# A change to a kernel

A Trainium2 kernel in Tile for eight cores. Each change is traced through the code before it is run; then its result is given, and at the end why.

## The inputs

From the reference program:

~~~python
D_MODEL = 2048
BATCH = 1
SEQ = 1024
DEPTH = 1
PE_DIM = 256
MIX_WIDTH = D_MODEL
ML_WIDTH = MIX_WIDTH // 2
ML_HEADS = 4
ML_DV = ML_WIDTH // ML_HEADS
ML_DQK = ML_DV // 2
ML_QK = ML_HEADS * ML_DQK
ML_CONV = 4
ML_CHUNK = 64
HG_WIDTH = MIX_WIDTH - ML_WIDTH
HG_EXPAND = 128
HG_HEADS = HG_WIDTH // HG_EXPAND
HG_DV = HG_WIDTH // HG_HEADS
HG_FDIM = HG_HEADS * HG_EXPAND
HG_CHUNK = 64
EPS = 1e-6
SPLIT_SIZES = (ML_QK, ML_QK, ML_WIDTH, ML_WIDTH, ML_WIDTH, ML_HEADS, ML_HEADS,
               HG_FDIM, HG_FDIM, HG_WIDTH, HG_WIDTH)
IN_COLS = sum(SPLIT_SIZES)
kernel_name = "hymba_mlstm_hgrn2_block"
_drawn_inputs = setup_float32
def setup_float32(seed: int = 0) -> dict:
    key = jax.random.key(0)
    ks = jax.random.split(key, 16)
    f32 = jnp.float32
    nrm = lambda k, shape, s: jax.random.normal(k, shape, f32) * s
    x = jax.random.normal(ks[0], (BATCH, SEQ, D_MODEL), f32)
    p = jax.random.normal(ks[1], (DEPTH, BATCH, SEQ, PE_DIM), f32)
    norm_w = 1.0 + nrm(ks[2], (DEPTH, D_MODEL), 0.05)
    w_in = nrm(ks[3], (DEPTH, D_MODEL, IN_COLS), D_MODEL ** -0.5)
    conv_w = nrm(ks[4], (DEPTH, ML_CONV, 2 * ML_QK), ML_CONV ** -0.5)
    conv_b = nrm(ks[5], (DEPTH, 2 * ML_QK), 0.02)
    ml_b_i = nrm(ks[6], (DEPTH, ML_HEADS), 0.1)
    ml_b_f = jnp.linspace(3.0, 6.0, ML_HEADS, dtype=f32)[None, :] + nrm(ks[7], (DEPTH, ML_HEADS), 0.1)
    ml_norm_w = 1.0 + nrm(ks[8], (DEPTH, ML_WIDTH), 0.05)
    hg_lb = nrm(ks[9], (DEPTH + 1, HG_FDIM), 0.1)
    hg_norm_w = 1.0 + nrm(ks[10], (DEPTH, HG_WIDTH), 0.05)
    w_out = nrm(ks[11], (DEPTH, MIX_WIDTH, D_MODEL), MIX_WIDTH ** -0.5)
    pe_norm_w = 1.0 + nrm(ks[12], (DEPTH, D_MODEL), 0.05)
    w_pg = nrm(ks[13], (DEPTH, D_MODEL, D_MODEL), D_MODEL ** -0.5)
    w_pe = nrm(ks[14], (DEPTH, PE_DIM, D_MODEL), PE_DIM ** -0.5)
    final_norm_w = 1.0 + nrm(ks[15], (D_MODEL,), 0.05)
    return {"x": x, "p": p, "norm_w": norm_w, "w_in": w_in, "conv_w": conv_w,
            "conv_b": conv_b, "ml_b_i": ml_b_i, "ml_b_f": ml_b_f, "ml_norm_w": ml_norm_w,
            "hg_lb": hg_lb, "hg_norm_w": hg_norm_w, "w_out": w_out, "pe_norm_w": pe_norm_w,
            "w_pg": w_pg, "w_pe": w_pe, "final_norm_w": final_norm_w}
def setup_float32(seed=0):
    import zlib
    import numpy as np
    out = dict(_drawn_inputs(seed))
    spreads = {}
    factors = {'conv_b': 8.0,
     'ml_b_i': 200.0,
     'ml_norm_w': 6.327,
     'hg_norm_w': 3.356,
     'pe_norm_w': 27.984}
    for name, (base, spread) in spreads.items():
        noise = np.random.default_rng([zlib.crc32(name.encode()), seed]).standard_normal(out[name].shape)
        drawn = base * np.exp(spread * noise) if base else spread * noise
        out[name] = __import__('jax').numpy.asarray(drawn.astype(out[name].dtype))
    for name, factor in factors.items():
        out[name] = (out[name] * factor).astype(out[name].dtype)
    return out
def setup_inputs():
    return {k: jnp.asarray(v).astype(jnp.bfloat16) for k, v in setup_float32(0).items()}
~~~

## The kernel

This version passes the check below.

~~~python
import contextlib
import math
import numpy as np
import ml_dtypes
import concourse.bass as bass
import concourse.tile as tile
from concourse import mybir
from concourse.libnrt import PhysicalAddress, get_dma_mask_from_physical, logical_to_physical_core_id
BF = mybir.dt.bfloat16
F32 = mybir.dt.float32
I32 = mybir.dt.int32
AF = mybir.ActivationFunctionType
OP = mybir.AluOpType
ALL = [list(range(8))]
EPS = 1e-6
LNS = -0.5 * math.log(128.0)
NLV = 8
HALVES = [64, 32, 16, 8, 4, 2, 1]
CORE8 = ("core_a", "core_b", "hbm")
WPG_ORDER = [4, 5, 6, 7, 8, 9, 14, 15, 10, 11, 12, 13, 0, 1, 2, 3]
HEAD4 = ("core_a", "core_b")
def input_shard_spec():
    return {
        "ml_b_i": (None, HEAD4),
        "ml_b_f": (None, HEAD4),
        "ml_norm_w": (None, CORE8),
        "hg_lb": (None, CORE8),
        "hg_norm_w": (None, CORE8),
    }
def _consts():
    t = np.arange(128)
    wm = np.zeros((128, NLV, 128), np.float32)
    mk = np.zeros((128, NLV, 128), np.float32)
    for l, h in enumerate(HALVES):
        for q in range(128):
            mid = (q // (2 * h)) * 2 * h + h
            if q < mid:
                wm[q + 1:mid, l, q] = 1.0
                mk[q, l, mid:mid + h] = 1.0
            else:
                wm[mid:q + 1, l, q] = 1.0
    wm[:, 7, :] = (t[:, None] <= t[None, :])
    mk[:, 7, :] = np.eye(128)
    us = (t[:, None] > t[None, :]).astype(np.float32)
    ident = np.eye(128, dtype=np.float32)
    big = np.where(t[:, None] <= t[None, :], 0.0, 1e30).astype(np.float32)
    bfc = np.concatenate([wm.reshape(128, -1), mk.reshape(128, -1), us, ident, big], axis=1)
    comb = ((t[:, None] % 32) == (t[None, :] % 32)).astype(np.float32)
    comb64 = ((t[:, None] % 64) == (np.arange(64)[None, :])).astype(np.float32)
    fc = np.concatenate([ident, comb, comb64], axis=1).astype(np.float32)
    return bfc.astype(ml_dtypes.bfloat16), fc
def kernel(tc, ins, outs):
    from contextlib import ExitStack
    with ExitStack() as es:
        _kernel(tc, ins, outs, es)
def _kernel(tc, ins, outs, es):
    nc = tc.nc
    V, S, T, P, G = nc.vector, nc.scalar, nc.tensor, nc.sync, nc.gpsimd
    cp = es.enter_context(tc.sbuf_pool(name="cp", bufs=1))
    wp = es.enter_context(tc.sbuf_pool(name="wp", bufs=1))
    sb = es.enter_context(tc.sbuf_pool(name="sb", bufs=1))
    d2 = es.enter_context(tc.sbuf_pool(name="d2", bufs=2))
    fr = es.enter_context(tc.sbuf_pool(name="fr", bufs=3))
    bp = es.enter_context(tc.sbuf_pool(name="bp", bufs=7))
    pj = es.enter_context(tc.psum_pool(name="pj", bufs=2))
    wk = es.enter_context(tc.psum_pool(name="wk", bufs=3))
    ac = es.enter_context(tc.psum_pool(name="ac", bufs=1))
    es.enter_context(tc.manual_schedule(engines={mybir.EngineType.Activation, mybir.EngineType.Pool}))
    def pjt(name):
        return pj.tile([128, 512], F32, name=name, tag="pj")
    def wkt(name, dt=F32, n=512):
        return wk.tile([128, n], dt, name=name, tag="wk")
    def f5(name):
        return fr.tile([128, 512], F32, name=name, tag="f")
    def b5(name):
        return bp.tile([128, 512], BF, name=name, tag="b")
    tab = [None]
    def lnexp():
        if tab[0] != "ln":
            S.preload_act_table_set("natural_log_exp_and_others")
            tab[0] = "ln"
    def sigm(**kw):
        tab[0] = "sig"
        S.activation(func=AF.Sigmoid, **kw)
    xT = [wp.tile([128, 16, 512], BF, name=f"xT{w}", tag=f"xT{w}") for w in range(2)]
    def load_xT(w, q):
        P.dma_start_transpose(out=xT[w][:, 4 * q:4 * q + 4, :],
                              in_=ins["x"][0, 512 * w:512 * w + 512, 512 * q:512 * q + 512])
    load_xT(0, 0)
    pid_p = P.partition_id()
    for q in range(1, 4):
        load_xT(0, q)
    bfc, fcn = _consts()
    cb = cp.tile([128, bfc.shape[1]], BF, name="cb")
    cf = cp.tile([128, fcn.shape[1]], F32, name="cf")
    cb_d = nc.inline_tensor(bfc, name="cbd")
    cf_d = nc.inline_tensor(fcn, name="cfd")
    WM = cb[:, 0:1024]
    MK = cb[:, 1024:2048]
    US = cb[:, 2048:2176]
    IDB = cb[:, 2176:2304]
    IDF = cf[:, 0:128]
    COMB = cf[:, 128:256]
    COMB64 = cf[:, 256:320]
    BIG = cb[:, 2304:2432]
    S.dma_start(out=cb[:, 2048:2432], in_=cb_d[:, 2048:2432])
    NR = 39
    vr = cp.tile([NR, 128], BF, name="vr")
    G.dma_start(out=vr[0:16, :], in_=ins["norm_w"][0].rearrange("(k p) -> k p", p=128))
    pid_s = S.partition_id()
    wi = ins["w_in"][0].rearrange("(k p) c -> p k c", p=128)
    win = {n: wp.tile([128, 16, 136 if n == "v" else 128], BF, name="w_" + n, tag="w_" + n)
           for n in ("f", "hq", "i", "q", "v", "g", "o", "z")}
    def ldw(eng, pid, n):
        src = {"f": pid * 128 + 5128, "hq": pid * 128 + 4104, "i": pid * 128 + 6152, "g": pid * 128 + 7176,
               "v": pid * 128 + 1024, "o": pid * 128 + 2048, "z": pid * 128 + 3072,
               "q": (pid // 2) * 128 + (pid % 2) * 512}[n]
        eng.dma_start(out=win[n][:, :, 0:128], in_=wi[:, :, bass.ds(src, 128)])
    ldw(S, pid_s, "hq")
    pid_g = G.partition_id()
    S.dma_start(out=cf[:], in_=cf_d[:])
    xrow = sb.tile([128, 2, 1024], BF, name="xrow", tag="F")
    xr_d = ins["x"][0, 512:1024, :].rearrange("(r t) d -> t r d", r=8)[:, bass.ds(pid_p, 1), :].rearrange("t o d -> t (o d)")
    for h in range(2):
        P.dma_start(out=xrow[64 * h:64 * h + 64, 0, :], in_=xr_d[:, 1024 * h:1024 * h + 1024])
    P.dma_start(out=cb[:, 0:2048], in_=cb_d[:, 0:2048])
    ldw(P, pid_p, "q")
    ldw(P, pid_p, "v")
    P.dma_start(out=win["v"][:, :, 128:136], in_=wi[:, :, 4096:4104])
    ldw(P, pid_p, "g")
    lbr = fr.tile([128, 2, 128], BF, name="lbr", tag="f")
    G.dma_start(out=lbr[:], in_=ins["hg_lb"][:, :].partition_broadcast(128))
    G.dma_start(out=vr[16:32, :], in_=ins["pe_norm_w"][0].rearrange("(k p) -> k p", p=128))
    qc = (pid_g // 2) * 128 + (pid_g % 2) * 512
    G.dma_start(out=vr[32:36, :], in_=ins["conv_w"][0, :, bass.ds(qc, 128)])
    G.dma_start(out=vr[36:37, :], in_=ins["conv_b"][:, bass.ds(qc, 128)])
    G.dma_start(out=vr[37:38, :], in_=ins["ml_norm_w"][:, :])
    G.dma_start(out=vr[38:39, :], in_=ins["hg_norm_w"][:, :])
    gbb = cp.tile([128, 2], BF, name="gbb")
    G.dma_start(out=gbb[:, 0:1], in_=ins["ml_b_i"][0].partition_broadcast(128))
    G.dma_start(out=gbb[:, 1:2], in_=ins["ml_b_f"][0].partition_broadcast(128))
    gb = cp.tile([128, 2], F32, name="gb")
    G.tensor_copy(gb[:], gbb[:])
    pid_v = V.partition_id()
    ones_b = cp.tile([128, 128], BF, name="ones_b")
    V.memset(ones_b[:], 1.0)
    epsc = cp.tile([128, 1], F32, name="epsc")
    V.memset(epsc[:], EPS)
    mhalf = cp.tile([128, 1], F32, name="mhalf")
    V.memset(mhalf[:], -0.5)
    lns = cp.tile([128, 1], F32, name="lns")
    V.memset(lns[:], LNS)
    def rsqrt_dve(x, name):
        it = d2.tile([128, 1], I32, name=name + "_i", tag="rs_i")
        y = d2.tile([128, 1], F32, name=name + "_y", tag="rs_y")
        t = d2.tile([128, 1], F32, name=name + "_t", tag="rs_t")
        V.tensor_scalar(out=it[:], in0=x.bitcast(I32), scalar1=1, scalar2=None, op0=OP.arith_shift_right)
        V.tensor_scalar(out=y[:].bitcast(I32), in0=it[:], scalar1=-1.0, scalar2=float(0x5F3759DF),
                        op0=OP.mult, op1=OP.add)
        for _ in range(2):
            V.scalar_tensor_tensor(out=t[:], in0=y[:], scalar=x, in1=y[:], op0=OP.mult, op1=OP.mult)
            V.tensor_scalar(out=t[:], in0=t[:], scalar1=-0.5, scalar2=1.5, op0=OP.mult, op1=OP.add)
            V.tensor_tensor(out=y[:], in0=y[:], in1=t[:], op=OP.mult)
        return y
    lb = cp.tile([128, 128], F32, name="lb")
    oml = cp.tile([128, 128], F32, name="oml")
    def jkt(name):
        return sb.tile([128, 128], BF, name=name, tag="jk")
    lbd = fr.tile([128, 128], F32, name="lbd", tag="f")
    V.tensor_tensor(out=lbd[:], in0=lbr[:, 0, :], in1=lbr[:, 1, :], op=OP.subtract)
    warm = wkt("warm")
    def wake(n):
        for _ in range(n):
            T.matmul(warm[:], ones_b[:], ones_b[:].unsqueeze(1).to_broadcast([128, 4, 128]), start=True, stop=True)
    wake(9)
    vc = cp.tile([128, NR], F32, name="vc")
    vtp = wkt("vtp", BF, 1024)
    T.transpose(vtp[:, 0:16], vr[0:16, :], IDB[0:16, 0:16])
    V.tensor_copy(vc[:, 0:16], vtp[:, 0:16])
    wake(10)
    RC = cp.tile([128, 2, 4], F32, name="RC")
    RRt = [None, None]
    RR = [None, None]
    def r3(ap):
        return ap.rearrange("p (r t) -> p r t", r=8)
    stp = [None, None]
    def row_squares():
        stp[0] = wkt("stp0")
        for q in range(8):
            t2 = (fr if q >= 5 else d2).tile([128, 2, 512], BF, name=f"sq{q}", tag="f" if q >= 5 else "sq")
            S.activation(out=t2[:], in_=xT[0][:, 2 * q:2 * q + 2, :], func=AF.Square)
            t = [t2[:, 0, :], t2[:, 1, :]]
            for j in range(2):
                T.matmul(stp[0][:], ones_b[:], t[j], start=(q == 0 and j == 0), stop=(q == 7 and j == 1))
            for k in range(2 * q, 2 * q + 2):
                V.tensor_scalar(out=xT[0][:, k, :], in0=xT[0][:, k, :], scalar1=vc[:, k:k + 1], scalar2=None, op0=OP.mult)
            if q == 1:
                wake(8)
                sigm(out=lb[:], in_=lbd[:])
                sigm(out=oml[:], in_=lbd[:], scale=-1.0)
                lnexp()
            if q == 4:
                ldw(S, pid_s, "f")
                ldw(S, pid_s, "i")
    def columns(w):
        jk = jkt(f"rj{w}")
        for c in range(4):
            V.scalar_tensor_tensor(out=jk[:].rearrange("p (r t) -> p r t", r=2), in0=RR[w][:, 2 * c:2 * c + 2, :], scalar=1.0,
                                   in1=IDF.rearrange("p (r t) -> p r t", r=2),
                                   op0=OP.mult, op1=OP.mult, accum_out=RC[:, w, c:c + 1])
    def scale_x(w):
        if tab[0] != "sig":
            S.preload_act_table_set("sigmoid_and_others")
            tab[0] = "sig"
        for k in range(12):
            S.activation(out=xT[w][:, k, :], in_=xT[w][:, k, :], func=AF.Copy, scale=vc[:, k:k + 1])
        for k in range(12, 16):
            V.tensor_scalar(out=xT[w][:, k, :], in0=xT[w][:, k, :], scalar1=vc[:, k:k + 1], scalar2=None, op0=OP.mult)
    row_squares()
    rr0 = sb.tile([128, 512], F32, name="RR0", tag="RR")
    S.activation(out=rr0[:], in_=stp[0][:], func=AF.Ln, scale=1.0 / 2048, bias=epsc[:])
    S.activation(out=rr0[:], in_=rr0[:], func=AF.Exp, scale=-0.5)
    RR[0] = r3(rr0[:])
    columns(0)
    rs = cp.tile([128, 1], F32, name="rs")
    S.activation(out=xrow[:, 1, :], in_=xrow[:, 0, :], func=AF.Square, accum_out=rs[:])
    mine = cp.tile([128, 65], F32, name="mine")
    every = cp.tile([128, 8, 65], F32, name="every")
    RR[1] = every[:, :, 0:64]
    DG = cp.tile([128, 4, 128], BF, name="DG")
    qkp = cp.tile([128, 516], BF, name="qkp")
    V.memset(qkp[:, 0:4], 0.0)
    Sf = cp.tile([128, 128], F32, name="Sf")
    Cf = cp.tile([128, 256], F32, name="Cf")
    Am = cp.tile([128, 512], BF, name="Am")
    V.memset(Am[:], 0.0)
    MKI = MK.bitcast(mybir.dt.uint16).rearrange("p (l t) -> p l t", l=NLV)
    mub = cp.tile([128, 6], F32, name="mub")
    V.memset(mub[:], 0.0)
    vx = cp.tile([128, 2, 4, 256], BF, name="vx")
    st = [dict() for _ in range(2)]
    def t512(name, dt=F32, tag=None):
        return sb.tile([128, 512], dt, name=name, tag=tag or name)
    def proj_col(w, n, name):
        ps = pjt(name)
        for k in range(16):
            T.matmul(ps[:], win[n][:, k, 0:128], xT[w][:, k, :], start=(k == 0), stop=(k == 15))
        return ps
    def proj_tok(w, n, name):
        ps = pjt(name)
        for c in range(4):
            for k in range(15, -1, -1):
                T.matmul(ps[:, 128 * c:128 * c + 128], xT[w][:, k, 128 * c:128 * c + 128], win[n][:, k, :],
                         start=(k == 15), stop=(k == 0))
        return ps
    def proj_hg(w):
        d = st[w]
        ps = proj_col(w, "hq", f"phq{w}")
        d["hq"] = d2.tile([128, 512], BF, name=f"hq{w}", tag="hq")
        with tc.high_priority():
            V.tensor_tensor(out=r3(d["hq"][:]), in0=r3(ps[:]), in1=RR[w], op=OP.mult)
        ps = proj_tok(w, "f", f"pf{w}")
        d["sg"] = t512(f"sg{w}", tag="sg")
        for c in range(4):
            sigm(out=d["sg"][:, 128 * c:128 * c + 128], in_=ps[:, 128 * c:128 * c + 128], scale=RC[:, w, c:c + 1])
        ps = proj_tok(w, "i", f"pi{w}")
        with tc.high_priority():
            V.tensor_tensor(out=vx[:, w, :, 0:128], in0=ps[:].rearrange("p (c e) -> p c e", c=4),
                            in1=RC[:, w, :].unsqueeze(2).to_broadcast([128, 4, 128]), op=OP.mult)
    def proj_ml(w):
        d = st[w]
        ps = proj_col(w, "q", f"pqk{w}")
        with tc.high_priority():
            if w == 1:
                V.tensor_copy(qkp[:, 1:4], qkp[:, 513:516])
            V.tensor_tensor(out=r3(qkp[:, 4:516]), in0=r3(ps[:]), in1=RR[w], op=OP.mult)
        d["gt"] = sb.tile([128, 4, 2], F32, name=f"gt{w}", tag="gt")
        for h in range(2):
            ps = pjt(f"pv{w}{h}")
            p3 = ps[:, 0:272].rearrange("p (c e) -> p c e", c=2)
            for c in range(2):
                for k in range(16):
                    T.matmul(ps[:, 136 * c:136 * c + 136], xT[w][:, k, 256 * h + 128 * c:256 * h + 128 * c + 128],
                             win["v"][:, k, :], start=(k == 0), stop=(k == 15))
            rc = RC[:, w, 2 * h:2 * h + 2].unsqueeze(2)
            pg = p3[:, :, 128:136].rearrange("p c (g h) -> p c g h", g=2)[:, :, :, bass.ds(pid_v // 2, 1)]
            with tc.high_priority():
                V.tensor_tensor(out=vx[:, w, 2 * h:2 * h + 2, 128:256], in0=p3[:, :, 0:128],
                                in1=rc.to_broadcast([128, 2, 128]), op=OP.mult)
                V.tensor_tensor(out=d["gt"][:, 2 * h:2 * h + 2, :], in0=pg.rearrange("p c g o -> p c (g o)"),
                                in1=rc.to_broadcast([128, 2, 2]), op=OP.mult)
    def qk_act(w):
        d = st[w]
        cv = wkt(f"cv{w}")
        with tc.high_priority():
            for j in range(4):
                T.matmul(cv[:], DG[:, j, :], qkp[:, 1 + j:513 + j], start=(j == 0), stop=(j == 3))
        s_ = b5(f"sqk{w}")
        sigm(out=s_[:], in_=cv[:], bias=vc[:, 36:37])
        o = sb.tile([128, 512], BF, name=f"qk{w}", tag=f"qk{w}")
        with tc.high_priority():
            V.scalar_tensor_tensor(out=o[:], in0=cv[:], scalar=vc[:, 36:37], in1=s_[:], op0=OP.add, op1=OP.mult)
        both = sb.tile([128, 2, 512], BF, name=f"both{w}", tag="both")
        with tc.collective(replica_groups=ALL, shared_outs=[both[:]], sems=1, stream=f"qk{w}") as c_:
            for arm in tc.SwitchCoreId([mybir.EngineType.Pool], n=512):
                rank = arm.logical % 8
                chip = arm.logical - rank
                tot = 0
                for peer in (rank - rank % 2, rank - rank % 2 + 1):
                    dst = logical_to_physical_core_id(chip + peer, arm.node_id_4)
                    pa = PhysicalAddress.from_phys(dst, node_id=arm.node_id_4)
                    c_.remote_dma(both[:, rank % 2, :], o[:], remote_sem=c_.sems[0], pid=pa.pnc, routing_id=pa.rid,
                                  dma_engine_mask=get_dma_mask_from_physical(int(arm) % 128, dst))
                    mine_ = logical_to_physical_core_id(arm.logical, arm.node_id_4)
                    src = logical_to_physical_core_id(chip + peer, arm.node_id_4)
                    tot += bin(get_dma_mask_from_physical(src, mine_)).count("1")
                c_.wait_inc(c_.sems[0], tot, acquire=[both[:]])
        d["q"], d["k"] = both[:, 0, :], both[:, 1, :]
    def bc4(ap):
        return ap.unsqueeze(1).to_broadcast([128, 4, 128])
    def hgA(w):
        d = st[w]
        m1 = d["sg"]
        m13 = m1[:].rearrange("p (c e) -> p c e", c=4)
        V.tensor_tensor(out=m13, in0=m13, in1=bc4(oml[:]), op=OP.mult)
        V.tensor_tensor(out=m13, in0=m13, in1=bc4(lb[:]), op=OP.add)
        lnexp()
        lf = b5(f"lf{w}")
        S.activation(out=lf[:], in_=m1[:], func=AF.Ln)
        kt = b5(f"kt{w}")
        V.tensor_scalar(out=kt[:], in0=m1[:], scalar1=-1.0, scalar2=1.0, op0=OP.mult, op1=OP.add)
        tp = wkt(f"ktp{w}", BF, 512)
        for c in range(4):
            T.transpose(tp[:, 128 * c:128 * c + 128], kt[:, 128 * c:128 * c + 128], IDB)
        hk = b5(f"hk{w}")
        S.copy(out=hk[:], in_=tp[:])
        F = sb.tile([128, NLV, 512], BF, name=f"F{w}", tag="F")
        dec = sb.tile([128, 4], F32, name=f"dec{w}", tag="dec")
        tl = wkt(f"tl{w}")
        for c in range(4):
            cs = slice(128 * c, 128 * c + 128)
            for hf in range(2):
                ex = wkt(f"ex{w}{c}{hf}")
                T.matmul(ex[:], lf[:, cs], WM[:, 512 * hf:512 * hf + 512], start=True, stop=True)
                S.activation(out=F[:, 4 * hf:4 * hf + 4, cs], in_=ex[:].rearrange("p (l t) -> p l t", l=4), func=AF.Exp)
                if hf:
                    S.activation(out=dec[:, c:c + 1], in_=ex[:, 511:512], func=AF.Exp)
            if c == 0:
                T.matmul(tl[:], US, lf[:], start=True, stop=True)
                kd = b5(f"te{w}")
                S.activation(out=kd[:], in_=tl[:], func=AF.Exp)
                V.tensor_tensor(out=kd[:], in0=kt[:], in1=kd[:], op=OP.mult)
        for l, h in enumerate(HALVES):
            for side, src in ((0, hk), (1, d["hq"])):
                f4 = F[:, l, :].rearrange("p (b s h) -> p b s h", s=2, h=h)[:, :, side, :]
                s4 = src[:].rearrange("p (b s h) -> p b s h", s=2, h=h)[:, :, side, :]
                V.tensor_tensor(out=f4, in0=f4, in1=s4, op=OP.mult)
        V.tensor_tensor(out=F[:, 7, :], in0=F[:, 7, :], in1=d["hq"][:], op=OP.mult)
        A3 = Am[:].rearrange("p (c t) -> p c t", c=4)
        for l in range(NLV):
            g = wkt(f"g{w}{l}")
            g3 = g[:].rearrange("p (c t) -> p c t", c=4)
            for c in range(4):
                cs = slice(128 * c, 128 * c + 128)
                if l < 7:
                    T.matmul(g[:, cs], F[:, l, cs], F[:, l, cs], start=True, stop=True)
                else:
                    T.matmul(g[:, cs], hk[:, cs], d["hq"][:, cs], start=True, stop=True)
            if l == 0:
                V.tensor_copy(A3[0:64, :, 64:128], g3[0:64, :, 64:128])
            elif l == 1:
                for o in (0, 64):
                    V.tensor_copy(A3[o:o + 32, :, o + 32:o + 64], g3[o:o + 32, :, o + 32:o + 64])
            else:
                V.copy_predicated(A3, MKI[:, l, :].unsqueeze(1).to_broadcast([128, 4, 128]), g3)
        ho = ac.tile([128, 512], F32, name=f"ho{w}", tag="ho")
        for c in range(4):
            cs = slice(128 * c, 128 * c + 128)
            first = (w == 0 and c == 0)
            vh = vx[:, w, c, 0:128]
            T.matmul(ho[:, cs], vh, Am[:, cs], start=True, stop=first)
            if not first:
                T.matmul(ho[:, cs], st[0]["Sb"][:], F[:, 7, cs], start=False, stop=True)
            if not (w == 1 and c == 3):
                su = wkt(f"su{w}{c}")
                T.matmul(su[:, 0:128], kd[:, cs], vh, start=True, stop=True)
                if first:
                    V.tensor_copy(Sf[:], su[:, 0:128])
                else:
                    V.scalar_tensor_tensor(out=Sf[:], in0=Sf[:], scalar=dec[:, c:c + 1], in1=su[:, 0:128],
                                           op0=OP.mult, op1=OP.add)
                sbt = sb.tile([128, 128], BF, name=f"Sb{w}{c}", tag="Sb")
                V.tensor_copy(sbt[:], Sf[:])
                st[0]["Sb"] = sbt
        d["ho"] = ho
    def hgB(w):
        d = st[w]
        ho = d["ho"]
        h2 = b5(f"hsq{w}")
        S.activation(out=h2[:], in_=ho[:], func=AF.Square)
        ss = wkt(f"hss{w}")
        T.matmul(ss[:], ones_b[:], h2[:], start=True, stop=True)
        rr = f5(f"hrr{w}")
        lnexp()
        S.activation(out=rr[:], in_=ss[:], func=AF.Ln, scale=1.0 / 128, bias=epsc[:])
        S.activation(out=rr[:], in_=rr[:], func=AF.Exp, scale=-0.5)
        hn = t512(f"hn{w}", BF, tag="hn")
        V.tensor_tensor(out=hn[:], in0=ho[:], in1=rr[:], op=OP.mult)
        d["hn"] = hn
    def mlA(w):
        d = st[w]
        gt = d["gt"]
        gc = sb.tile([128, 8], F32, name=f"gc{w}", tag="gc")
        V.tensor_scalar(out=gc[:, 0:4], in0=gt[:, :, 0], scalar1=gb[:, 0:1], scalar2=None, op0=OP.add)
        fa = sb.tile([128, 4], F32, name=f"fa{w}", tag="fa")
        V.tensor_scalar(out=fa[:], in0=gt[:, :, 1], scalar1=gb[:, 1:2], scalar2=None, op0=OP.add)
        ab = sb.tile([128, 4], F32, name=f"ab{w}", tag="ab")
        lnexp()
        S.activation(out=ab[:], in_=fa[:], func=AF.Abs)
        S.activation(out=ab[:], in_=ab[:], func=AF.Exp, scale=-1.0)
        S.activation(out=ab[:], in_=ab[:], func=AF.Ln, bias=1.0)
        V.scalar_tensor_tensor(out=gc[:, 4:8], in0=fa[:], scalar=0.0, in1=ab[:], op0=OP.min, op1=OP.subtract)
        gh = sb.tile([128, 2, 8], BF, name=f"gh{w}", tag="gh")
        V.tensor_copy(gh[:, 0, :], gc[:])
        V.tensor_tensor(out=gh[:, 1, :], in0=gc[:], in1=gh[:, 0, :], op=OP.subtract)
        d["gc"] = gh
    def mlA2(w):
        d = st[w]
        gc = d["gc"]
        ip = wkt(f"ip{w}")
        lp = wkt(f"lp{w}")
        hp_ = tc.high_priority()
        hp_.__enter__()
        for tl_, o in ((lp, 4), (ip, 0)):
            for c in range(4):
                for j in range(2):
                    T.matmul(tl_[:, 128 * c:128 * c + 128], gc[:, j, o + c:o + c + 1].to_broadcast([128, 128]), IDB,
                             start=(j == 0), stop=(j == 1))
        br = f5(f"br{w}")
        V.tensor_tensor_scan(out=br[:], data0=lp[:], data1=cb[:, 0:512], initial=(0.0 if w == 0 else mub[:, 5:6]),
                             op0=OP.add, op1=OP.bypass)
        ar = f5(f"ar{w}")
        V.tensor_tensor(out=ar[:], in0=ip[:], in1=br[:], op=OP.subtract)
        mu = f5(f"mu{w}")
        if w == 1:
            V.tensor_copy(mub[:, 0:1], mub[:, 4:5])
        V.tensor_tensor_scan(out=mu[:], data0=ar[:], data1=ar[:], initial=mub[:, 0:1], op0=OP.max, op1=OP.max)
        V.tensor_copy(mub[:, 1:5], mu[:, 127:512:128])
        hp_.__exit__(None, None, None)
        V.tensor_copy(mub[:, 5:6], br[:, 511:512])
        acl = sb.tile([128, 4], F32, name=f"acl{w}", tag="acl")
        jk = jkt(f"jk{w}")
        for c in range(4):
            V.scalar_tensor_tensor(out=jk[:], in0=ar[:, 128 * c:128 * c + 128], scalar=1.0, in1=IDF,
                                   op0=OP.mult, op1=OP.mult, accum_out=acl[:, c:c + 1])
        ec = sb.tile([128, 8], F32, name=f"ec{w}", tag="ec")
        V.tensor_tensor(out=ec[:, 0:4], in0=acl[:], in1=mub[:, 1:5], op=OP.subtract)
        V.tensor_tensor(out=ec[:, 4:8], in0=mub[:, 0:4], in1=mub[:, 1:5], op=OP.subtract)
        S.activation(out=ec[:, 0:4], in_=ec[:, 0:4], func=AF.Exp, bias=lns[:])
        S.activation(out=ec[:, 4:8], in_=ec[:, 4:8], func=AF.Exp)
        kp = wkt(f"kp{w}", BF, 512)
        for c in range(4):
            T.transpose(kp[:, 128 * c:128 * c + 128], d["k"][:, 128 * c:128 * c + 128], IDB)
        kw = b5(f"kw{w}")
        for c in range(4):
            cs = slice(128 * c, 128 * c + 128)
            S.activation(out=kw[:, cs], in_=kp[:, cs], func=AF.Copy, scale=ec[:, c:c + 1])
        for c in range(4):
            cs = slice(128 * c, 128 * c + 128)
            V.scalar_tensor_tensor(out=ar[:, cs], in0=mu[:, cs], scalar=acl[:, c:c + 1], in1=BIG,
                                   op0=OP.subtract, op1=OP.max)
        db = b5(f"db{w}")
        S.activation(out=db[:], in_=ar[:], func=AF.Exp, scale=-1.0, bias=lns[:])
        qw = b5(f"wi{w}")
        for c in range(4):
            cs = slice(128 * c, 128 * c + 128)
            S.activation(out=qw[:, cs], in_=mu[:, cs], func=AF.Exp, scale=-1.0, bias=mub[:, c:c + 1])
        V.tensor_tensor(out=qw[:], in0=d["q"], in1=qw[:], op=OP.mult)
        V.tensor_tensor(out=br[:], in0=br[:], in1=mu[:], op=OP.add)
        V.tensor_scalar(out=br[:], in0=br[:], scalar1=-1.0, scalar2=40.0, op0=OP.mult, op1=OP.min)
        S.activation(out=br[:], in_=br[:], func=AF.Exp)
        sp = wkt(f"sp{w}")
        for c in range(4):
            cs = slice(128 * c, 128 * c + 128)
            T.matmul(sp[:, cs], d["k"][:, cs], d["q"][:, cs], start=True, stop=True)
        pm = b5(f"pm{w}")
        V.tensor_tensor(out=pm[:], in0=sp[:], in1=db[:], op=OP.mult)
        num = ac.tile([128, 512], F32, name=f"num{w}", tag="num")
        den = ac.tile([128, 512], F32, name=f"den{w}", tag="den")
        for c in range(4):
            cs = slice(128 * c, 128 * c + 128)
            first = (w == 0 and c == 0)
            T.matmul(num[:, cs], vx[:, w, c, 128:256], pm[:, cs], start=True, stop=first)
            T.matmul(den[:, cs], ones_b[:], pm[:, cs], start=True, stop=first)
            if not first:
                T.matmul(num[:, cs], st[0]["Cb"][:, 0:128], qw[:, cs], start=False, stop=True)
                T.matmul(den[:, cs], st[0]["Cb"][:, 128:256], qw[:, cs], start=False, stop=True)
            if not (w == 1 and c == 3):
                cu = wkt(f"cu{w}{c}")
                T.matmul(cu[:, 0:128], kw[:, cs], vx[:, w, c, 128:256], start=True, stop=True)
                T.matmul(cu[:, 128:256], kw[:, cs], ones_b[:], start=True, stop=True)
                if first:
                    V.tensor_copy(Cf[:], cu[:, 0:256])
                else:
                    V.scalar_tensor_tensor(out=Cf[:], in0=Cf[:], scalar=ec[:, 4 + c:5 + c], in1=cu[:, 0:256],
                                           op0=OP.mult, op1=OP.add)
                cbt = sb.tile([128, 256], BF, name=f"Cb{w}{c}", tag="Cb")
                V.tensor_copy(cbt[:], Cf[:])
                st[0]["Cb"] = cbt
        d["num"], d["den"], d["em"] = num, den, br
    def mlB(w):
        d = st[w]
        num, den, em = d["num"], d["den"], d["em"]
        n2 = b5(f"n2{w}")
        S.activation(out=n2[:], in_=num[:], func=AF.Square)
        da = f5(f"da{w}")
        S.activation(out=da[:], in_=den[:], func=AF.Abs)
        V.tensor_tensor(out=da[:], in0=da[:], in1=em[:], op=OP.max)
        V.scalar_tensor_tensor(out=da[:], in0=da[:], scalar=128.0 * EPS, in1=da[:], op0=OP.mult, op1=OP.mult)
        ss = wkt(f"nss{w}")
        T.matmul(ss[:], ones_b[:], n2[:], start=True, stop=True)
        msg = sb.tile([128, 8, 128], BF, name=f"msg{w}", tag="msg")
        V.tensor_tensor(out=msg[:, :, 64:128], in0=r3(ss[:]), in1=r3(da[:]), op=OP.add)
        S.activation(out=msg[:, :, 0:64], in_=r3(num[:]), func=AF.Copy, scale=vc[:, 37:38])
        d["msg"] = msg
    def gates_mm(w, names):
        d = st[w]
        for nm in names:
            ps = proj_col(w, nm, f"p{nm}{w}")
            t = t512(f"g{nm}{w}", BF, tag=f"g{nm}")
            with (tc.high_priority() if w == 0 else contextlib.nullcontext()):
                V.tensor_tensor(out=r3(t[:]), in0=r3(ps[:]), in1=RR[w], op=OP.mult)
            d["g" + nm] = t
    def a2a(dst, src):
        with tc.collective(replica_groups=ALL, shared_outs=[dst], sems=1) as c_:
            c_.remote_dma_broadcast_einops(dst, src, remote_sem=c_.sems[0], rearrange="R p S f -> S p R f")
            c_.wait_inc(c_.sems[0], 16, acquire=[dst])
    def gates_sig(w):
        d = st[w]
        for nm in ("g", "o", "z"):
            d["sg_" if nm == "g" else "s" + nm] = b5(f"sg{nm}{w}")
            sigm(out=d["sg_" if nm == "g" else "s" + nm][:], in_=d["g" + nm][:])
    def gates_h(w):
        d = st[w]
        V.tensor_tensor(out=d["sg_"][:], in0=d["sg_"][:], in1=d["gg"][:], op=OP.mult)
        yb = b5(f"yb{w}")
        V.scalar_tensor_tensor(out=yb[:], in0=d["hn"][:], scalar=vc[:, 38:39], in1=d["sg_"][:], op0=OP.mult, op1=OP.mult)
        V.tensor_tensor(out=d["sz"][:], in0=d["sz"][:], in1=d["gz"][:], op=OP.mult)
        V.tensor_tensor(out=d["sz"][:], in0=d["sz"][:], in1=d["so"][:], op=OP.mult)
        d["yh"] = sb.tile([128, 8, 64], BF, name=f"yh{w}", tag=f"yh{w}")
        a2a(d["yh"][:], r3(yb[:]))
    def gates_m(w):
        d = st[w]
        V.tensor_tensor(out=d["msg"][:, :, 0:64], in0=d["msg"][:, :, 0:64], in1=r3(d["sz"][:]), op=OP.mult)
        mr = sb.tile([128, 8, 128], BF, name=f"mr{w}", tag=f"mr{w}")
        a2a(mr[:], d["msg"][:])
        d["mr"] = mr
    def mlfix(w):
        d = st[w]
        mr = d["mr"]
        ssv = mr[:, :, 64:128].rearrange("p (h s) t -> p h s t", s=2)
        s2 = fr.tile([128, 4, 64], F32, name=f"s2{w}", tag="f")
        V.tensor_tensor(out=s2[:], in0=ssv[:, :, 0, :], in1=ssv[:, :, 1, :], op=OP.add)
        lnexp()
        S.activation(out=s2[:], in_=s2[:], func=AF.Ln, scale=1.0 / 256)
        S.activation(out=s2[:], in_=s2[:], func=AF.Exp, scale=-0.5)
        for s in range(2):
            yv = mr[:, :, 0:64].rearrange("p (h s) t -> p h s t", s=2)[:, :, s, :]
            V.tensor_tensor(out=yv, in0=yv, in1=s2[:], op=OP.mult)
    wout = wp.tile([128, 12, 2048], BF, name="wout")
    wout_b = [None]
    wo_d = ins["w_out"][0].rearrange("(k p) c -> p k c", p=128)
    wg_d = ins["w_pg"][0].rearrange("(k p) c -> p k c", p=128)
    wpg = {}
    pn = cp.tile([64, 2, 256], BF, name="pn")
    fw = cp.tile([128, 512], BF, name="fw")
    pn = cp.tile([64, 2, 256], BF, name="pn")
    def wo(k):
        return wout[:, k - 4, :] if k >= 4 else wout_b[0][:, k, :]
    def load_wout():
        for k in (0, 4, 8):
            G.tensor_copy(wout[:, k, 0:1], st[0]["k"][:, 0:1])
        for q in (2, 3, 1):
            P.dma_start(out=wout[:, 4 * q - 4:4 * q, :], in_=wo_d[:, 4 * q:4 * q + 4, :])
    def load_wout_b():
        wout_b[0] = wp.tile([128, 4, 2048], BF, name="wout_b", tag="wob")
        G.tensor_copy(wout_b[0][:, 0, 0:1], st[0]["k"][:, 0:1])
        P.dma_start(out=wout_b[0][:], in_=wo_d[:, 0:4, :])
        for h in range(4):
            P.dma_start(out=fw[32 * h:32 * h + 32, :], in_=ins["final_norm_w"][512 * h:512 * h + 512].partition_broadcast(32))
    def load_wpg4(k0, tag):
        t = wp.tile([128, 4, 2048], BF, name=f"wpg{k0}", tag=tag)
        for j in range(4):
            wpg[k0 + j] = t[:, j, :]
        P.dma_start(out=t[:], in_=wg_d[:, k0:k0 + 4, :])
    def load_wpg(k, tag):
        t = wp.tile([128, 2176 if tag == "w_v" else 2048], BF, name=f"wpg{k}", tag=tag)
        wpg[k] = t[:, 0:2048]
        P.dma_start(out=wpg[k], in_=wg_d[:, k, :])
    xo = [None]
    def load_xo():
        t = wp.tile([128, 4, 512], BF, name="xo", tag="w_z")
        xr = ins["x"][0].rearrange("(w r s t) d -> t r w s d", w=2, r=8, s=2)
        for q in range(4):
            for w in range(2):
                P.dma_start(out=t[32 * q:32 * q + 32, 2 * w:2 * w + 2, :],
                            in_=xr[:, bass.ds(pid_p, 1), w, :, 512 * q:512 * q + 512].rearrange("t o s d -> t (o s) d"))
        xo[0] = t
    esb = cp.tile([128, 4, 512], BF, name="esb")
    def load_wpe():
        wpe = wp.tile([128, 2, 2048], BF, name="wpe", tag="wob")
        G.tensor_copy(wpe[:, 0, 0:1], every[:, 7, 64:65])
        P.dma_start(out=pn[:], in_=ins["p"][0, 0].rearrange("(w r t) d -> t r w d", w=2, r=8)[:, bass.ds(pid_p, 1)]
                    .rearrange("t o w d -> t (o w) d"))
        P.dma_start(out=wpe[:], in_=ins["w_pe"][0].rearrange("(k p) c -> p k c", p=128))
        return wpe
    def e_stage(wpe):
        pt = wkt("pt", BF, 1024)
        for w in range(2):
            for k in range(2):
                T.transpose(pt[:, (2 * w + k) * 64:(2 * w + k) * 64 + 64], pn[:, w, 128 * k:128 * k + 128], IDB[0:64, 0:64])
        pT = bp.tile([128, 2, 2, 64], BF, name="pT", tag="b")
        V.tensor_copy(pT[:].rearrange("p a b c -> p (a b c)"), pt[:, 0:256])
        for w in range(2):
            for s in range(2):
                ps = ac.tile([128, 512], F32, name=f"pe{w}{s}", tag="den" if s else "num")
                for k in range(2):
                    for q in range(4):
                        T.matmul(ps[32 * q:32 * q + 32, :], pT[:, w, k, 32 * s:32 * s + 32], wpe[:, k, 512 * q:512 * q + 512],
                                 start=(k == 0), stop=(k == 1), tile_position=(0, 32 * q))
                S.copy(out=esb[:, 2 * w + s, :], in_=ps[:])
    def rowscale(acc, name, pool=False):
        pp = wkt(name + "_p")
        for i, a in enumerate(acc):
            T.matmul(pp[:, 0:1], COMB, a, start=(i == 0), stop=(i == len(acc) - 1))
        ms = d2.tile([128, 1], F32, name=name + "_m", tag="rs_m")
        V.tensor_scalar(out=ms[:], in0=pp[:, 0:1], scalar1=1.0 / 2048, scalar2=EPS, op0=OP.mult, op1=OP.add)
        if pool:
            G.tensor_tensor(out=ms[:], in0=ms[:], in1=mhalf[:], op=OP.pow)
            return ms
        return rsqrt_dve(ms[:], name)
    pw = vc[:, 16:32].rearrange("p (q j) -> p j q", q=4)
    obw = [None, None]
    def phase2a(w, s):
        d = st[w]
        u = {}
        d["sub%d" % s] = u
        hp = ac.tile([128, 512], F32, name="hp10", tag="ho") if (w, s) == (1, 0) else pjt(f"hp{w}{s}")
        for kk in range(16):
            k = (kk + 8) % 16
            lhs = d["yh"][:, k - 8, 32 * s:32 * s + 32] if k >= 8 else d["mr"][:, k, 32 * s:32 * s + 32]
            for q in range(4):
                T.matmul(hp[32 * q:32 * q + 32, :], lhs, wo(k)[:, 512 * q:512 * q + 512],
                         start=(kk == 0), stop=(kk == 15), tile_position=(0, 32 * q))
        hg2 = d2.tile([128, 2, 512], BF, name=f"hb{w}{s}", tag="sq")
        u["hb"], u["gs"] = hb, _ = hg2[:, 0, :], hg2[:, 1, :]
        u["hT"] = hT = d2.tile([128, 4, 4, 32], BF, name=f"hT{w}{s}", tag="hT")
        V.tensor_tensor(out=hb, in0=hp[:], in1=xo[0][:, 2 * w + s, :], op=OP.add)
        tp = wkt(f"htp{w}{s}", BF, 512)
        for j in range(4):
            T.transpose(tp[:, 128 * j:128 * j + 128], hb[:, 128 * j:128 * j + 128], IDB)
        V.tensor_tensor(out=hT[:], in0=tp[:].rearrange("p (j q t) -> p j q t", j=4, q=4),
                        in1=pw.unsqueeze(3).to_broadcast([128, 4, 4, 32]), op=OP.mult)
    def phase2s(w, s):
        u = st[w]["sub%d" % s]
        gs = u["gs"]
        hss = d2.tile([128, 1], F32, name=f"hss_{w}{s}", tag="hss_")
        S.activation(out=gs, in_=u["hb"], func=AF.Square, accum_out=hss[:])
        u["r1"] = rowscale([hss[:]], f"r1{w}{s}")
    def phase2b(w, s, lo=0, hi=512, ps=None):
        u = st[w]["sub%d" % s]
        gp = pjt(f"gp{w}{s}") if ps is None else ac.tile([128, 512], F32, name=f"gp{w}{s}{lo}", tag=ps)
        u.setdefault("gp", []).append((lo, hi, gp))
        for i, k in enumerate(WPG_ORDER):
            for q in range(4):
                T.matmul(gp[32 * q:32 * q + 32, 0:hi - lo], u["hT"][:, k % 4, k // 4, :], wpg[k][:, 512 * q + lo:512 * q + hi],
                         start=(i == 0), stop=(i == 15), tile_position=(0, 32 * q))
    def phase2g(w, s, part):
        u = st[w]["sub%d" % s]
        hb, gs = u["hb"], u["gs"]
        lo, hi, gp = u["gp"][part]
        if part == 0:
            u["fss"] = d2.tile([128, 2], F32, name=f"fss{w}{s}", tag="fss")
        cs = slice(lo, hi)
        sigm(out=gs[:, cs], in_=gp[:, 0:hi - lo], scale=u["r1"][:])
        V.tensor_tensor(out=gs[:, cs], in0=gs[:, cs], in1=esb[:, 2 * w + s, cs], op=OP.mult)
        V.tensor_tensor(out=hb[:, cs], in0=hb[:, cs], in1=gs[:, cs], op=OP.add)
        S.activation(out=gs[:, cs], in_=hb[:, cs], func=AF.Square, accum_out=u["fss"][:, part:part + 1])
    def phase2c(w, s):
        u = st[w]["sub%d" % s]
        hb, fss = u["hb"], u["fss"]
        r2 = rowscale([fss[:, h:h + 1] for h in range(len(u["gp"]))], f"r2{w}{s}", pool=(w == 1))
        V.tensor_tensor(out=hb, in0=hb, in1=fw[:], op=OP.mult)
        if w == 0 and s == 0:
            obt = sb.tile([128, 4, 512], BF, name="ob", tag="F")
            obw[0], obw[1] = obt[:, 0:2, :], obt[:, 2:4, :]
        V.tensor_scalar(out=obw[w][:, s, :], in0=hb, scalar1=r2[:], scalar2=None, op0=OP.mult)
    od = outs[0][0].rearrange("(w r s t) (q c) -> w s q r t c", w=2, r=8, s=2, q=4)
    def out_stage(w, subs, tag, compute):
        n = len(subs)
        ea = nc.dram_tensor(f"ea{tag}", [8, 128, n, 512], BF)
        with tc.collective(replica_groups=ALL, shared_outs=[ea[:]], sems=1, stream=f"out{tag}") as c_:
            compute()
            src = obw[w][:, subs[0]:subs[0] + n, :]
            for arm in tc.SwitchCoreId([mybir.EngineType.Pool, mybir.EngineType.SP], n=512):
                rank = arm.logical % 8
                chip = arm.logical - rank
                dst = logical_to_physical_core_id(chip, arm.node_id_4)
                pa = PhysicalAddress.from_phys(dst, node_id=arm.node_id_4)
                mask = get_dma_mask_from_physical(int(arm) % 128, dst)
                c_.remote_dma(ea[rank], src, remote_sem=c_.sems[0], pid=pa.pnc, routing_id=pa.rid, dma_engine_mask=mask)
                if rank == 0:
                    tot = 0
                    for o in range(8):
                        o_ = logical_to_physical_core_id(chip + o, arm.node_id_4)
                        tot += bin(get_dma_mask_from_physical(o_, dst)).count("1")
                    c_.wait_inc(c_.sems[0], tot, acquire=[ea[:]])
                    for i, s in enumerate(subs):
                        for q in range(4):
                            P.dma_start(out=od[w, s, q], in_=ea[:, 32 * q:32 * q + 32, i, :])
    def late_vectors():
        vtq = wkt("vtq", BF, 1024)
        T.transpose(vtq[:, 512:512 + NR], vr[:], IDB[0:NR, 0:NR])
        V.tensor_copy(vc[:, 16:NR], vtq[:, 512 + 16:512 + NR])
        for j in range(4):
            V.tensor_scalar(out=DG[:, j, :], in0=IDB, scalar1=vc[:, 32 + j:33 + j], scalar2=None, op0=OP.mult)
    def gather_rr1():
        rp = wkt("rp")
        lnexp()
        T.matmul(rp[:, 0:64], rs[:].to_broadcast([128, 128]), COMB64, start=True, stop=True)
        S.activation(out=mine[:, 0:64], in_=rp[:, 0:64], func=AF.Ln, scale=1.0 / 2048, bias=epsc[:])
        S.activation(out=mine[:, 0:64], in_=mine[:, 0:64], func=AF.Exp, scale=-0.5)
        G.tensor_copy(mine[:, 64:65], xT[0][:, 15, 0:1])
        G.tensor_copy(every[:, 0, 64:65], xT[0][:, 15, 0:1])
        with tc.collective(replica_groups=ALL, shared_outs=[every[:]], sems=1) as c_:
            c_.remote_dma_broadcast_einops(every[:], mine[:], remote_sem=c_.sems[0], repeat="R p f -> S p R f")
            c_.wait_inc(c_.sems[0], 16, acquire=[every[:]])
        G.tensor_copy(xT[1][:, 0, 0:1], every[:, 7, 64:65])
        for q in range(4):
            load_xT(1, q)
    proj_hg(0)
    gather_rr1()
    late_vectors()
    wpe_ = load_wpe()
    for n in ("o", "z"):
        G.tensor_copy(win[n][:, 0, 0:1], every[:, 7, 64:65])
        ldw(P, pid_p, n)
    hgA(0)
    proj_ml(0)
    scale_x(1)
    qk_act(0)
    gates_mm(0, ("g",))
    columns(1)
    load_wout()
    mlA(0)
    hgB(0)
    e_stage(wpe_)
    load_wout_b()
    mlA2(0)
    gates_mm(0, ("o", "z"))
    load_wpg4(0, "xT0")
    gates_sig(0)
    mlB(0)
    gates_h(0)
    gates_m(0)
    proj_hg(1)
    hgA(1)
    for k, tag in ((4, "w_hq"), (5, "w_f"), (6, "w_i")):
        load_wpg(k, tag)
    proj_ml(1)
    gates_mm(1, ("g",))
    for k, tag in ((7, "w_q"), (8, "w_k"), (9, "w_v")):
        load_wpg(k, tag)
    qk_act(1)
    mlA(1)
    hgB(1)
    mlfix(0)
    mlA2(1)
    gates_mm(1, ("o", "z"))
    load_wpg(14, "w_g")
    load_wpg(15, "w_o")
    load_xo()
    load_wpg4(10, "xT1")
    gates_sig(1)
    gates_h(1)
    phase2a(0, 0)
    mlB(1)
    gates_m(1)
    phase2a(0, 1)
    for s in range(2):
        phase2s(0, s)
    phase2b(0, 0)
    phase2g(0, 0, 0)
    phase2b(0, 1)
    out_stage(0, [0], "00", lambda: phase2c(0, 0))
    mlfix(1)
    phase2a(1, 0)
    phase2g(0, 1, 0)
    out_stage(0, [1], "01", lambda: phase2c(0, 1))
    phase2a(1, 1)
    phase2s(1, 0)
    phase2s(1, 1)
    phase2b(1, 0)
    phase2g(1, 0, 0)
    phase2b(1, 1, 0, 384, "num")
    out_stage(1, [0], "10", lambda: phase2c(1, 0))
    phase2b(1, 1, 384, 512, "den")
    phase2g(1, 1, 0)
    phase2g(1, 1, 1)
    out_stage(1, [1], "11", lambda: phase2c(1, 1))
~~~

## The check

Each version is built for the chip and then run in the instruction-level simulator with its race detector on. The run must end, and the outputs must be finite and agree with the reference within bounds. A version can fail by a data race, a semaphore race, a deadlock, NaN or inf, wrong values, a read of memory that it has not written, or a refusal by the build. The simulator fills memory that was never written with NaN and refuses most reads of bytes that still belong to an earlier tile. Tile gives a tile its slot at its first write; tiles of one tag take their slots in the order in which the code first writes them, while other ready work may be reordered; a deadlock over slots is found when the kernel is built.

## Change 1, to the kernel above

~~~diff
--- before.py
+++ after.py
@@ -45,7 +45,7 @@
     ident = np.eye(128, dtype=np.float32)
     big = np.where(t[:, None] <= t[None, :], 0.0, 1e30).astype(np.float32)
     bfc = np.concatenate([wm.reshape(128, -1), mk.reshape(128, -1), us, ident, big], axis=1)
-    comb = ((t[:, None] % 32) == (t[None, :] % 32)).astype(np.float32)
+    comb = ((t[:, None] % 32) == (t[None, :] % 32)).astype(np.float32) / 2048
     comb64 = ((t[:, None] % 64) == (np.arange(64)[None, :])).astype(np.float32)
     fc = np.concatenate([ident, comb, comb64], axis=1).astype(np.float32)
     return bfc.astype(ml_dtypes.bfloat16), fc
@@ -208,14 +208,12 @@
             V.scalar_tensor_tensor(out=jk[:].rearrange("p (r t) -> p r t", r=2), in0=RR[w][:, 2 * c:2 * c + 2, :], scalar=1.0,
                                    in1=IDF.rearrange("p (r t) -> p r t", r=2),
                                    op0=OP.mult, op1=OP.mult, accum_out=RC[:, w, c:c + 1])
-    def scale_x(w):
-        if tab[0] != "sig":
-            S.preload_act_table_set("sigmoid_and_others")
-            tab[0] = "sig"
-        for k in range(12):
-            S.activation(out=xT[w][:, k, :], in_=xT[w][:, k, :], func=AF.Copy, scale=vc[:, k:k + 1])
-        for k in range(12, 16):
-            V.tensor_scalar(out=xT[w][:, k, :], in0=xT[w][:, k, :], scalar1=vc[:, k:k + 1], scalar2=None, op0=OP.mult)
+    def scale_x(w, eng):
+        for k in range(8) if eng is S else range(8, 16):
+            if eng is S:
+                S.activation(out=xT[w][:, k, :], in_=xT[w][:, k, :], func=AF.Copy, scale=vc[:, k:k + 1])
+            else:
+                eng.tensor_scalar(out=xT[w][:, k, :], in0=xT[w][:, k, :], scalar1=vc[:, k:k + 1], scalar2=None, op0=OP.mult)
     row_squares()
     rr0 = sb.tile([128, 512], F32, name="RR0", tag="RR")
     S.activation(out=rr0[:], in_=stp[0][:], func=AF.Ln, scale=1.0 / 2048, bias=epsc[:])
@@ -291,7 +289,7 @@
                                 in1=rc.to_broadcast([128, 2, 2]), op=OP.mult)
     def qk_act(w):
         d = st[w]
-        cv = wkt(f"cv{w}")
+        cv = ac.tile([128, 512], F32, name=f"cv{w}", tag="den")
         with tc.high_priority():
             for j in range(4):
                 T.matmul(cv[:], DG[:, j, :], qkp[:, 1 + j:513 + j], start=(j == 0), stop=(j == 3))
@@ -632,12 +630,13 @@
     def rowscale(acc, name, pool=False):
         pp = wkt(name + "_p")
         for i, a in enumerate(acc):
-            T.matmul(pp[:, 0:1], COMB, a, start=(i == 0), stop=(i == len(acc) - 1))
+            T.matmul(pp[:, 0:1], COMB, a, start=(i == 0), stop=False)
+        T.matmul(pp[:, 0:1], IDF, epsc[:], start=False, stop=True)
         ms = d2.tile([128, 1], F32, name=name + "_m", tag="rs_m")
-        V.tensor_scalar(out=ms[:], in0=pp[:, 0:1], scalar1=1.0 / 2048, scalar2=EPS, op0=OP.mult, op1=OP.add)
         if pool:
-            G.tensor_tensor(out=ms[:], in0=ms[:], in1=mhalf[:], op=OP.pow)
+            G.tensor_tensor(out=ms[:], in0=pp[:, 0:1], in1=mhalf[:], op=OP.pow)
             return ms
+        V.tensor_copy(ms[:], pp[:, 0:1])
         return rsqrt_dve(ms[:], name)
     pw = vc[:, 16:32].rearrange("p (q j) -> p j q", q=4)
     obw = [None, None]
@@ -666,7 +665,7 @@
         gs = u["gs"]
         hss = d2.tile([128, 1], F32, name=f"hss_{w}{s}", tag="hss_")
         S.activation(out=gs, in_=u["hb"], func=AF.Square, accum_out=hss[:])
-        u["r1"] = rowscale([hss[:]], f"r1{w}{s}")
+        u["r1"] = rowscale([hss[:]], f"r1{w}{s}", pool=(w == 1))
     def phase2b(w, s, lo=0, hi=512, ps=None):
         u = st[w]["sub%d" % s]
         gp = pjt(f"gp{w}{s}") if ps is None else ac.tile([128, 512], F32, name=f"gp{w}{s}{lo}", tag=ps)
@@ -696,28 +695,30 @@
             obw[0], obw[1] = obt[:, 0:2, :], obt[:, 2:4, :]
         V.tensor_scalar(out=obw[w][:, s, :], in0=hb, scalar1=r2[:], scalar2=None, op0=OP.mult)
     od = outs[0][0].rearrange("(w r s t) (q c) -> w s q r t c", w=2, r=8, s=2, q=4)
-    def out_stage(w, subs, tag, compute):
-        n = len(subs)
-        ea = nc.dram_tensor(f"ea{tag}", [8, 128, n, 512], BF)
-        with tc.collective(replica_groups=ALL, shared_outs=[ea[:]], sems=1, stream=f"out{tag}") as c_:
+    def out_stage(w, s, parts, compute):
+        tag = f"{w}{s}"
+        n = 128 // parts
+        ea = [nc.dram_tensor(f"ea{tag}{h}", [8, n, 512], BF) for h in range(parts)]
+        with tc.collective(replica_groups=ALL, shared_outs=[e[:] for e in ea], sems=parts, stream=f"out{tag}") as c_:
             compute()
-            src = obw[w][:, subs[0]:subs[0] + n, :]
             for arm in tc.SwitchCoreId([mybir.EngineType.Pool, mybir.EngineType.SP], n=512):
                 rank = arm.logical % 8
                 chip = arm.logical - rank
                 dst = logical_to_physical_core_id(chip, arm.node_id_4)
                 pa = PhysicalAddress.from_phys(dst, node_id=arm.node_id_4)
                 mask = get_dma_mask_from_physical(int(arm) % 128, dst)
-                c_.remote_dma(ea[rank], src, remote_sem=c_.sems[0], pid=pa.pnc, routing_id=pa.rid, dma_engine_mask=mask)
+                for h in range(parts):
+                    c_.remote_dma(ea[h][rank], obw[w][n * h:n * h + n, s, :], remote_sem=c_.sems[h], pid=pa.pnc,
+                                  routing_id=pa.rid, dma_engine_mask=mask)
                 if rank == 0:
                     tot = 0
                     for o in range(8):
                         o_ = logical_to_physical_core_id(chip + o, arm.node_id_4)
                         tot += bin(get_dma_mask_from_physical(o_, dst)).count("1")
-                    c_.wait_inc(c_.sems[0], tot, acquire=[ea[:]])
-                    for i, s in enumerate(subs):
-                        for q in range(4):
-                            P.dma_start(out=od[w, s, q], in_=ea[:, 32 * q:32 * q + 32, i, :])
+                    for h in range(parts):
+                        c_.wait_inc(c_.sems[h], tot, acquire=[ea[h][:]])
+                        for q in range(4 // parts):
+                            P.dma_start(out=od[w, s, q + h * (4 // parts)], in_=ea[h][:, 32 * q:32 * q + 32, :])
     def late_vectors():
         vtq = wkt("vtq", BF, 1024)
         T.transpose(vtq[:, 512:512 + NR], vr[:], IDB[0:NR, 0:NR])
@@ -747,8 +748,9 @@
         ldw(P, pid_p, n)
     hgA(0)
     proj_ml(0)
-    scale_x(1)
     qk_act(0)
+    scale_x(1, S)
+    scale_x(1, G)
     gates_mm(0, ("g",))
     columns(1)
     load_wout()
@@ -792,19 +794,19 @@
     phase2b(0, 0)
     phase2g(0, 0, 0)
     phase2b(0, 1)
-    out_stage(0, [0], "00", lambda: phase2c(0, 0))
+    out_stage(0, 0, 1, lambda: phase2c(0, 0))
     mlfix(1)
     phase2a(1, 0)
     phase2g(0, 1, 0)
-    out_stage(0, [1], "01", lambda: phase2c(0, 1))
+    out_stage(0, 1, 1, lambda: phase2c(0, 1))
     phase2a(1, 1)
     phase2s(1, 0)
     phase2s(1, 1)
     phase2b(1, 0)
     phase2g(1, 0, 0)
-    phase2b(1, 1, 0, 384, "num")
-    out_stage(1, [0], "10", lambda: phase2c(1, 0))
-    phase2b(1, 1, 384, 512, "den")
+    phase2b(1, 1, 0, 320, "num")
+    out_stage(1, 0, 1, lambda: phase2c(1, 0))
+    phase2b(1, 1, 320, 512, "den")
     phase2g(1, 1, 0)
     phase2g(1, 1, 1)
-    out_stage(1, [1], "11", lambda: phase2c(1, 1))
+    out_stage(1, 1, 2, lambda: phase2c(1, 1))
~~~

### Trace

1. The diff, hunk by hunk.
 - `comb` is divided by 2048; it is stored in `fc`, so `cf[:, 128:256]` (COMB) changes.
 - `scale_x(w, eng)` splits `xT[w]` into k 0..7 on Scalar and 8..15 on the passed engine; the preload of `sigmoid_and_others` goes.
 - `cv{w}` moves from the `wk` PSUM tag to `ac` tag "den" (one slot).
 - `rowscale` adds an `IDF` x `epsc` matmul into `pp`, drops the `V.tensor_scalar`, and gives `pp[:, 0:1]` to `G.tensor_tensor` when pooled and to `V.tensor_copy` otherwise.
 - `phase2s` passes `pool=(w == 1)`.
 - `out_stage(w, s, parts, compute)` has `parts` DRAM tensors and semaphores.
 - `qk_act(0)` moves ahead of `scale_x(1, S)` and `scale_x(1, G)`.
 - The split in `phase2b(1, 1, ...)` goes from 384/128 to 320/192, and the last output stage uses two parts.

2. COMB. Does another reader see the scale? The only use is `T.matmul(pp[:, 0:1], COMB, a, ...)` in `rowscale`; `gather_rr1` uses COMB64, which is unchanged. 1/2048 is a power of two and `cf` is F32, so the entries are exact. The sum is now the mean directly, which replaces the `scalar1=1.0 / 2048` removed below.

3. `scale_x`. k 0..7 and 8..15 cover 16 planes with no overlap. The Pool form is a `tensor_scalar` from SBUF bf16 to SBUF bf16 with `vc[:, k:k + 1]`, an F32 SBUF [128, 1] scalar; k = 8, 11 and 15 index columns 8, 11 and 15, written by `V.tensor_copy(vc[:, 0:16], vtp[:, 0:16])`. No PSUM is involved. `proj_hg(1)` reads `xT[1]` afterwards, and Tile derives that dependency. The table state: `qk_act(0)` now comes first, and its `sigm` sets `tab[0] = "sig"`; a later `mlA(0)` calls `lnexp()`, which therefore reloads. `AF.Copy` is one of the cheap functions that the Trainium skill (ScalarE: Activation LUTs) puts in every set. The removed preload leaves no function without its set.

4. Pool order with `scale_x(1, G)` after the qk collective. Could Pool wait for something behind itself? The collective waits for both peers' `o`, which come from `proj_ml(0)` and the Scalar `sigm`, neither behind this scaling. The eight Pool multiplies need `xT[1]`, loaded by SP after `G.tensor_copy(xT[1][:, 0, 0:1], every[:, 7, 64:65])`, which is earlier on Pool. No cycle forms.

5. Tag "den" with one slot. First writes in code order: cv0, pe01, pe11, den0, cv1, den1, gp11 at 320. cv0 is read by `sigm` and by the `V.scalar_tensor_tensor` in `qk_act(0)`, both before `e_stage`. den0 is last read by `S.activation(out=da[:], in_=den[:], func=AF.Abs)` in `mlB(0)`, ahead of `qk_act(1)`. cv1 is consumed inside `qk_act(1)`, ahead of `mlA2(1)`; den1 in `mlB(1)`, ahead of `phase2b(1, 1, 320, 512, "den")`. Each holder finishes with readers earlier in the code than the next writer. The bank count stays 2 + 3 + 3 = 8.

6. `rowscale` accumulation. For one entry: COMB matmul with `start=True, stop=False`, then `T.matmul(pp[:, 0:1], IDF, epsc[:], start=False, stop=True)`. For two entries: start True, False, then the IDF one. Operands are F32 [128, 128] and F32 [128, 1]; IDF is symmetric, so each partition gains EPS once. The value equals mean + EPS as before. The unpooled branch copies `pp` to `ms` on Vector, which may read PSUM.

7. `rowscale`, pooled branch: `G.tensor_tensor(out=ms[:], in0=pp[:, 0:1], in1=mhalf[:], op=OP.pow)`. Is `pp` in memory Pool can reach? `pp = wkt(name + "_p")`, and `wkt` takes from `wk`, made by `tc.psum_pool(name="wk", bufs=3)`. So `in0` is a PSUM operand, and `G` is `nc.gpsimd`. The Trainium skill (PSUM — Partial Sum Buffer) states that GpSimd has no PSUM port at all and that any GpSimd op with a PSUM operand fails the compiler's verifier. In the old code, `V.tensor_scalar(out=ms[:], in0=pp[:, 0:1], ...)` evacuated first and Pool read `ms` in SBUF; that line is gone. No other line copies `pp` before the Pool op.

8. Is the branch really built? `phase2c(1, 0)` and `phase2c(1, 1)` pass `pool=(w == 1)`, which is True, and `phase2s(1, 0)` and `phase2s(1, 1)` now do too. Python unrolls all four calls, so four Pool instructions carry a PSUM input on every core. The explicit `G.` leaves no engine choice to move them elsewhere.

9. Tag "rs_m", two slots. r1_10 and r1_11 now return `ms` itself, so both slots stay live. r2_10 needs the slot of r1_10, whose last reader is the `sigm` in `phase2g(1, 0, 0)`, earlier in the code. r2_11 can take r1_11's, last read in `phase2g(1, 1, 1)`, also earlier. The slots pass on.

10. `out_stage`. parts = 1: n = 128, `ea[0]` is [8, 128, 512], h = 0, source rows 0..127, q runs 0..3 into `od[w, s, q]`. parts = 2: n = 64; h = 0 sends rows 0..63, giving od q 0 and 1; h = 1 sends rows 64..127, giving od q 0 + 2 and 1 + 2. The row bands 32q within each half match. Each half has its own semaphore and its own `tot`, and the acquire names `ea[h][:]` before its reads. The wait order h = 0, 1 cannot block, since every core sends both before rank 0 waits.

11. Split 320/192. Part 0 covers columns 0..319, part 1 320..511; `gp[:, 0:hi - lo]` is 320 and 192 F32, within 512. `fss` columns 0 and 1 are written by the two `phase2g` calls, and `range(len(u["gp"]))` is 2. For (1, 0) the length is 1. All sums are complete.

12. Weighing. The table switch, the shared "den" slot, the small scale tiles and the split output close on the printed lines. The Pool read of `pp` is present unconditionally in four instructions and breaks a rule that holds before any run, so it comes before any timing-dependent effect. The forecast is a refusal at the build because of a GpSimd operand in PSUM.

Verdict before the run: the build refuses it (chance of passing: 3 in 100).

### Result

The version was refused by the build.

~~~text
ValueError: I-6945 (InstTensorTensor): ins[0], tensor 'r110_p_6941', is in PSUM, which the Pool engine (nc.gpsimd) cannot read or write, and the compiler refuses it. Issue this instruction on nc.vector or nc.scalar, or give it a tensor in SBUF
~~~

## Trying a fix

Step 7 of the trace already found this fault: the message's tensor 'r110_p_6941' is `pp` of `rowscale` for r110, the first pooled call, from `phase2s(1, 0)`, and `ins[0]` is `pp[:, 0:1]`. A repair must evacuate `pp` on Vector into `ms` before either branch, so that Pool reads SBUF.

~~~diff
--- before.py
+++ after.py
@@ -634,8 +634,8 @@
         T.matmul(pp[:, 0:1], IDF, epsc[:], start=False, stop=True)
         ms = d2.tile([128, 1], F32, name=name + "_m", tag="rs_m")
+        V.tensor_copy(ms[:], pp[:, 0:1])
         if pool:
-            G.tensor_tensor(out=ms[:], in0=pp[:, 0:1], in1=mhalf[:], op=OP.pow)
+            G.tensor_tensor(out=ms[:], in0=ms[:], in1=mhalf[:], op=OP.pow)
             return ms
-        V.tensor_copy(ms[:], pp[:, 0:1])
         return rsqrt_dve(ms[:], name)
     pw = vc[:, 16:32].rearrange("p (q j) -> p j q", q=4)
~~~

The copy to `ms` now precedes both branches, so all four pooled calls read SBUF, as in the version that passed, and the mean plus EPS stays unscaled. No tile is added and the `rs_m` slots still pass on. What remains is a second fault that the refusal hid: the two-part `out_stage`, the shared "den" slot, or the Pool scaling of `xT[1]`. Those closed on the printed lines, so a pass is likely. Chance of passing: 80 in 100.

The patched version passed the check.

The patched version passed the check; it was not run on a chip. The patch cures the fault: Pool now reads `ms` in SBUF, and the sum reaches it through a Vector copy. The scaled `COMB`, the `IDF` matmul and `pool=(w == 1)` in `phase2s` stay. What it gives up is Pool's direct read of the sum: the pooled calls again need a Vector instruction. The try says that the copy must be made on Vector, which is too strict: Scalar can read PSUM too, so a copy there would also give Pool a tensor in SBUF. The other hunks passed together, and no run tested one of them alone.

## Why change 1 failed

The deciding rule is that GpSimd can neither read nor write PSUM; the build's message says so, and so does the Trainium skill's page "PSUM — Partial Sum Buffer". Before the change, the two pooled calls from `phase2c(1, 0)` and `phase2c(1, 1)` were protected by `V.tensor_scalar(out=ms[:], in0=pp[:, 0:1], ...)`, which moved the sum into SBUF ahead of Pool.

On a chip. The build refuses this version, so no program exists and nothing reaches a chip.

The trace in hindsight. The trace's forecast of a refusal was right, and steps 7 and 8 decided it: the first found the PSUM operand, and the second counted four pooled calls, which recounts as `phase2s` and `phase2c`, each for (1, 0) and (1, 1).

Other numbers recount too: 2 + 3 + 3 PSUM banks, 16 planes of `xT`, 320 + 192 columns, and rows 0..63 and 64..127 for the two output parts.

The refusal settles only the Pool operand. Steps 4 and 10 describe the waits loosely: `c_.wait_inc` only declares a count and holds no engine, so Pool does not wait in the qk collective for the peers' `o`, and rank 0's wait falls on the later reads of `ea[h]`. Their conclusions, that no cycle forms and that the wait order cannot block, stand. Step 10 is also false where it gives each half its own `tot`: the code computes one `tot` per output stage, and the waits of both halves use it, which fits because every core sends both halves with the same mask.

The doubts closed in steps 3, 4, 5, 10 and 11 are in lines that the patch leaves alone, and the patched version passed with them. It also keeps the `IDF` matmul of step 6. For step 9 it keeps the `ms` tile and its later readers, but the first write of a pooled `ms` moves from Pool to Vector.

To carry over. Check every operand of each GpSimd instruction: one in PSUM, read or written, is refused. A change that removes the Vector or Scalar instruction that copied a matmul result out of PSUM is one way to get there, so check the engine of each instruction that then reads the PSUM tile directly.
